# A change to a kernel

A Trainium2 kernel in raw Bass. Each change is traced through the code before it is run; then its result is given, and at the end why.

## The inputs

From the reference program:

~~~python
D_MODEL = 1024
BATCH = 1
SEQ = 256
DEPTH = 2
HEAD_DIM = 64
N_HEADS = D_MODEL // HEAD_DIM
SB_HEADS = N_HEADS // 4
DIL_HEADS = N_HEADS - SB_HEADS
DIL_PATTERNS = ((128, 1), (512, 4), (2048, 16))
DIL_GROUP_HEADS = DIL_HEADS // len(DIL_PATTERNS)
OUT_WIDTH = (SB_HEADS + DIL_GROUP_HEADS) * HEAD_DIM
BLOCK = 128
N_BUCKETS = 32
MAX_DISTANCE = 2048
D_FF = 2816
RWKV_HEAD = 64
RWKV_HEADS = D_MODEL // RWKV_HEAD
D_DECAY_LORA = 64
D_AAA_LORA = 64
D_GATE_LORA = 160
NORM_EPS = 1e-6
GN_EPS = 64e-5
NEG_INF = -1e30
N_EVEN = (DEPTH + 1) // 2
N_ODD = DEPTH // 2
D_PLE = 256
D_POOL = 512
D_CONV = D_MODEL - D_POOL
POOL_WINDOWS = (2, 4, 8, 16)
N_POOL_GROUPS = len(POOL_WINDOWS)
POOL_GROUP_DIM = D_POOL // N_POOL_GROUPS
CONV_WIDTH = 31
D_IN_PROJ = D_POOL + 2 * D_CONV
D_FF_DENSE = 2816
N_EXPERTS = 8
TOP_K = 2
D_FF_EXPERT = 3584
N_DENSE = (DEPTH + 1) // 2
N_MOE = DEPTH // 2
DEEPNORM_ALPHA = (2.0 * DEPTH) ** 0.25
DEEPNORM_BETA = (8.0 * DEPTH) ** -0.25
def setup_inputs(seed=0):
    out = dict(first_inputs(seed))
    for name, value in second_inputs(seed + 1).items():
        if name != "x":
            out[name + "_2"] = value
    return out
def setup_inputs(seed=0):
    import zlib
    import numpy as np
    out = dict(_drawn_inputs(seed))
    spreads = {}
    factors = {'attn_q_norm': 7.901,
     'attn_k_norm': 7.716,
     'rw_w1': 8.0,
     'rw_w2': 8.0,
     'rw_a2': 2.903,
     'rw_kk': 80.579,
     'rw_lnx_b': 8.0,
     'pool_scale_2': 23.347,
     'conv_b_2': 6.582,
     'conv_ln_g_2': 27.573,
     'conv_ln_b_2': 29.994}
    for name, (base, spread) in spreads.items():
        noise = np.random.default_rng([zlib.crc32(name.encode()), seed]).standard_normal(out[name].shape)
        drawn = base * np.exp(spread * noise) if base else spread * noise
        out[name] = __import__('jax').numpy.asarray(drawn.astype(out[name].dtype))
    for name, factor in factors.items():
        out[name] = (out[name] * factor).astype(out[name].dtype)
    return out
~~~

## The kernel

This version passes the check below. Parts that the changes do not touch are left out, as marked.

~~~python
from contextlib import ExitStack
import numpy as np
# ... lines 3 to 8 stand in the diff
P = 128
D = 1024
T = 256
KT = D // P
TT = T // P
D_FF = 2816
D_FF_EXPERT = 3584
N_EXPERTS = 8
CHUNK = 256
UNIT = KT * CHUNK
HEAD = 64
# ... lines 20 to 22 left out
N_GROUPS = len(DIL_PATTERNS)
GROUP_HEADS = DIL_HEADS // N_GROUPS
# ... lines 25 to 31 left out
PAD_CONV = CONV_WIDTH - 1
# ... lines 33 to 39 stand in the diff
    ("rw_kk", KT), ("rw_ka", KT), ("rw_rk", KT), ("rw_lnx_g", KT), ("rw_lnx_b", KT),
    ("attn_q_norm", 1), ("attn_k_norm", 1), ("pool_scale_2", 8), ("conv_w_2", 2 * CONV_WIDTH * 4),
# ... lines 42 to 44 left out
PARAM_AT = {}
# ... lines 46 to 53 left out
CONST_AT = {}
# ... lines 55 to 58 left out
N_LOGIT = P + 2 * P
def constant_arrays():
    row, col = np.arange(P)[:, None], np.arange(P)[None, :]
    c = np.zeros((P, N_CONST), np.float32)
    def put(name, value):
        at = CONST_AT[name]
# ... lines 65 to 76 left out
    before = (row < col).astype(np.float32)
# ... lines 78 to 88 left out
    upto = (same & (row <= col)).astype(np.float32)
# ... lines 90 to 99 left out
    return {"consts": c, "stick_mask": stick, "dilated_mask": dil, "rwkv_masks": rw,
            "inverse_count": np.ascontiguousarray(count), "expert_rows": pick.reshape(N_EXPERTS, -1)}
def bucket_of_distance():
# ... lines 103 to 108 stand in the diff
    def wait(self, *tokens):
        for token in tokens:
            if token is None:
                continue
            semaphore, value = token
            if self.waited.get(id(semaphore), 0) < value:
                self.waited[id(semaphore)] = value
                self.handle.wait_ge(semaphore, value)
    def counts(self, instruction):
        instruction.then_inc(self.semaphore, 1)
        self.count += 1
# ... lines 120 to 139 stand in the diff
        mean = sb("mean", T)
        bank = [ctx.enter_context(nc.psum_tensor(f"bank{i}", [P, 512], F32)) for i in range(8)]
        pe = Engine(nc.tensor, sem("pe_done"))
        dve = Engine(nc.vector, sem("dve_done"))
# ... lines 144 to 150 stand in the diff
        def load_small(engine, dst, src):
# ... lines 152 to 166 stand in the diff
            at = CONST_AT[name]
            return const[:, at:at + dict(CONSTS)[name]]
        ident, ones, head_ones, later = con("ident"), con("ones"), con("head_ones"), con("later")
        def blk(tile, k, w=T):
            return tile[:, k * w:(k + 1) * w]
        free = [None] * 8
        turn = [0]
        def next_bank():
            turn[0] += 1
            i = 4 + turn[0] % 4
            pe.wait(free[i])
            return i
        def mm(dst, lhsT, rhs, start, stop, shared=False):
            return nc.tensor.matmul(dst, lhsT, rhs, start=start, stop=stop, skip_group_check=shared)
        params_in = load_small(act, param[:, :], dram["params"])
        consts_in = load_small(act, const[:, :], dram["consts"])
        x_in = load_small(act, x[:, :], dram["x"])
# ... lines 184 to 190 stand in the diff
                if square:
                    act.wait(source_tokens[k], state["sq_read"])
                    token = act.counts(nc.scalar.activation(blk(sq, k), blk(source, k), ACT.Square))
                    pe.wait(token)
                    piece = blk(sq, k)
                else:
                    pe.wait(source_tokens[k])
                    piece = blk(source, k)
# ... lines 199 to 203 left out
        def reciprocal_std(b, done, n, eps):
            act.wait(done, dve.now())
            t = act.counts(nc.scalar.activation(std[:, :], bank[b][:, 0:T], ACT.Sqrt, bias=con(eps), scale=1.0 / n))
# ... lines 207 to 219 stand in the diff
            t = act.counts(nc.scalar.mul(mean[:, :], bank[b][:, 0:T], 1.0 / (n_k * P)))
            free[b] = t
            dve.wait(t)
            centred = [dve.counts(nc.vector.tensor_tensor(blk(z, k), blk(z, k), mean[:, :], ALU.subtract))
                       for k in range(n_k)]
            b, done = feature_mean(centred, z, n_k, ones, True)
# ... lines 226 to 299 stand in the diff
            for c in range(KT):
                dve.wait(done[c // 2])
                t = dve.counts(nc.vector.scalar_tensor_tensor(
                    blk(x, c), bank[c // 2][:, (c % 2) * T:(c % 2 + 1) * T], scale, blk(x, c),
                    ALU.mult, ALU.add))
# ... lines 305 to 314 stand in the diff
                             blk(src, k), k == 0, k == KT - 1)
# ... lines 316 to 321 stand in the diff
            bias = arena[:, 3 * A:3 * A + GROUP_HEADS * N_GROUPS * N_LOGIT]
            at = 3 * A + GROUP_HEADS * N_GROUPS * N_LOGIT
            dmask = arena[:, at:at + N_GROUPS * N_LOGIT]
            at += N_GROUPS * N_LOGIT
            smask = arena[:, at:at + N_LOGIT]
# ... lines 327 to 333 stand in the diff
            smask_in = load_small(act, smask, dram["stick_mask"])
# ... lines 335 to 340 left out
            def to_sbuf(tile, block, b, done):
                act.wait(done)
                t = act.counts(nc.scalar.copy(tile[:, block * T:(block + 2) * T], bank[b][:, :]))
# ... lines 344 to 364 stand in the diff
                i = norm_at[0] % 2
# ... lines 366 to 368 left out
                dve.wait(token, norm_read[i])
                piece = blk(tile, block)
# ... lines 371 to 375 left out
                act.wait(done, dve.now())
                t = act.counts(nc.scalar.activation(s_s, bank[b][:, 0:T], ACT.Sqrt, bias=con("eps_rms"),
                                                    scale=1.0 / HEAD))
# ... lines 379 to 381 left out
                dve.wait(t)
# ... lines 383 to 399 stand in the diff
            for i in range(3):
# ... lines 401 to 406 left out
            merged_tokens = []
            for h in range(SB_HEADS):
                rows = slice(HEAD * (h % 2), HEAD * (h % 2) + HEAD)
# ... lines 410 to 459 left out
            for j in range(GROUP_HEADS):
# ... lines 461 to 532 left out
                act.wait(done)
# ... lines 534 to 551 stand in the diff
            A = KT * T
            r, kx, v, ld, a, g = (arena[:, i * A:(i + 1) * A] for i in range(6))
# ... lines 554 to 560 stand in the diff
            xx3 = xx.rearrange("p (k t) -> p k t", k=KT)
            dve.wait(*h_tokens)
            dve.wait(pe.now(), act.now())
# ... lines 564 to 567 left out
            def mixed(which, i):
                dve.wait(xm_read[i])
                return [dve.counts(nc.vector.scalar_tensor_tensor(
                    blk(xm[i], k), blk(xx, k), col("rw_mix", which * KT + k), blk(xn, k), ALU.mult, ALU.add))
# ... lines 572 to 578 stand in the diff
                xm_read[i] = done
# ... lines 580 to 588 left out
            n_in, w_in = take("lora_in", 0, P, 2 * KT * HEAD)
            n_out, w_out = take("lora_out", 0, HEAD, 2 * D)
            lt = {}
            for i, (tokens, src, func) in enumerate(((tok_w, xm[1], ACT.Tanh), (tok_a, xm[0], ACT.Copy))):
                b = next_bank()
                for k in range(KT):
                    pe.wait(tokens[k])
# ... lines 596 to 605 left out
            for i, (dst, offset) in enumerate(((ld, "rw_w0"), (a, "rw_a0"))):
                pe.wait(lt[i])
                for c in range(0, KT, 2):
# ... lines 609 to 615 left out
                    for j in range(2):
                        t = act.counts(nc.scalar.activation(blk(dst, c + j), bank[b][:, j * T:(j + 1) * T],
                                                            ACT.Sigmoid, bias=col(offset, c + j), scale=1.0))
# ... lines 619 to 625 stand in the diff
            n, w = take("gate_out", 0)
            pe.wait(t)
            for c in range(0, KT, 2):
# ... lines 629 to 636 left out
                t = act.counts(nc.scalar.copy(g[:, c * T:(c + 2) * T], bank[b][:, :]))
# ... lines 638 to 648 stand in the diff
                     ("Ti", T), ("TiT", T), ("X", T), ("Xs", P), ("U", P), ("S", P), ("WC", 4)]
            assert sum(n for name, n in names if name not in elsewhere) <= slot_cols
            final = [None] * KT
            def pair(kt, slot):
                at = 6 * A + slot * slot_cols
# ... lines 654 to 688 left out
                act.wait(dve.now())
# ... lines 690 to 697 left out
                pe.wait(dve.now(), free[b1])
# ... lines 699 to 881 left out
            while queue or running:
                for slot in range(2):
                    if slot not in running and queue:
                        running[slot] = pair(queue.pop(0), slot)
                    if slot in running and next(running[slot], "end") == "end":
                        del running[slot]
# ... lines 888 to 894 stand in the diff
                                                           bank[b][:, j * T:(j + 1) * T], ALU.add))
                    tokens.append(t)
                free[b] = t
            return tokens
        def pool_conv_mixer(layer, x_tokens):
            A = KT * T
            UP = T + PAD_POOL
            VP = T + PAD_CONV
            at = [0]
            def piece(n):
                at[0] += n
                return arena[:, at[0] - n:at[0]]
            up, s_a, s_b = piece(4 * UP), piece(4 * UP), piece(4 * UP)
            vp, val = piece(4 * VP), piece(4 * T)
            y = piece(4 * T)
            cat = piece(A)
# ... lines 911 to 913 left out
            gate = piece(4 * T)
            act.wait(pe.now(), dve.now(), pool.now())
# ... lines 916 to 918 left out
            pool.wait(pe.now(), dve.now(), act.now())
# ... lines 920 to 935 stand in the diff
                dve.wait(t, t_val)
                for j in range(2):
                    g = 2 * u + j
# ... lines 939 to 945 stand in the diff
# ... lines 946 to 949 left out
            for i, w in enumerate(POOL_WINDOWS):
                half = w // 2
                dst = spare[i]
# ... lines 953 to 978 left out
            cat_tok = [None] * KT
            pe.wait(t)
            for u in range(2):
                b = next_bank()
                for j in range(2):
                    g = 2 * u + j
                    ins = mm(bank[b][:, j * T:(j + 1) * T], w[:, g * P:(g + 1) * P], blk(dd, g), True, True)
                done = pe.counts(ins)
# ... lines 987 to 1022 stand in the diff
                    z_tok.append(dve.counts(nc.vector.scalar_tensor_tensor(
# ... lines 1024 to 1026 left out
        def norm_to_x(z, z_tok, gain, bias, layer):
            def finish(k):
                t = dve.counts(nc.vector.scalar_tensor_tensor(blk(z, k), blk(z, k), col(gain, layer * KT + k),
                                                              rstd[:, :], ALU.mult, ALU.mult))
# ... lines 1031 to 1037 stand in the diff
                dve.wait(done[c // 2])
# ... lines 1039 to 1042 left out
        def router(x_tokens):
            A = KT * T
            rows = arena[0:N_EXPERTS, 0:N_EXPERTS * P]
# ... lines 1046 to 1048 left out
            act.wait(pe.now(), dve.now(), pool.now())
# ... lines 1050 to 1053 left out
            for tt in range(TT):
                for k in range(KT):
                    pe.wait(x_tokens[k])
# ... lines 1057 to 1103 left out
        def per_layer_gate(layer, x_tokens):
            A = KT * T
# ... lines 1106 to 1124 stand in the diff
                dve.wait(t, p_done)
# ... lines 1126 to 1128 left out
            dve.wait(t, pe.now())
            return [dve.counts(nc.vector.tensor_tensor(blk(x, k), blk(x, k), blk(prod, k), ALU.add))
                    for k in range(KT)]
        def store(x_tokens):
            nat = arena[:, 0:TT * D]
            act.wait(pe.now(), dve.now(), pool.now())
            for tt in range(TT):
                for half in range(2):
                    b = next_bank()
                    for i in range(4):
                        k = 4 * half + i
                        pe.wait(x_tokens[k])
# ... lines 1141 to 1148 left out
            nc.scalar.dma_start(out.rearrange("(s p) d -> p s d", p=P),
                                nat.rearrange("p (s d) -> p s d", s=TT)).then_inc(out_written, 16)
            act.wait((out_written, 16))
        names1 = ("ffn_w_gate", "ffn_w_up", "ffn_w_down")
        FFN_UNITS = D_FF // CHUNK
# ... lines 1154 to 1193 stand in the diff
    return np.ascontiguousarray(w.transpose(0, 3, 2, 1, 4)).reshape(-1, P, UNIT)
# ... lines 1195 to 1200 left out
def lay_out(inp):
# ... lines 1202 to 1204 left out
    cols = []
# ... lines 1206 to 1221 left out
    d["lora_in"] = np.concatenate([k_tiles(inp["rw_w1"]), k_tiles(inp["rw_a1"])], axis=1)[None]
# ... lines 1223 to 1232 left out
    rows = []
    for j in range(GROUP_HEADS):
        for tile in range(TT):
            dist = tile * P + np.arange(P)[:, None] - np.arange(P * (tile + 1))[None, :]
            at = bucket[np.maximum(dist, 0)]
# ... lines 1238 to 1241 left out
def kernel(**inputs):
# ... lines 1243 to 1245 left out
    nc = bacc.Bacc("TRN2", target_bir_lowering=False, num_devices=1)
# ... lines 1247 to 1252 stand in the diff
~~~

## The check

Each version is built for the chip and then run in the instruction-level simulator with its race detector on. The run must end, and the outputs must be finite and agree with the reference within bounds. A version can fail by a data race, a semaphore race, a deadlock, NaN or inf, wrong values, a read of memory that it has not written, or a refusal by the build. The simulator fills memory that was never written with NaN and refuses most reads of bytes that still belong to an earlier tile.

## Change 1, to the kernel above

~~~diff
--- before.py
+++ after.py
@@ -3,6 +3,7 @@
 import concourse.bass as bass
 from concourse import mybir
 F32 = mybir.dt.float32
+F32R = mybir.dt.float32r
 ALU = mybir.AluOpType
 ACT = mybir.ActivationFunctionType
 AX_X = mybir.AxisListType.X
@@ -33,7 +34,10 @@
 POOL_WINDOWS = (2, 4, 8, 16)
 PAD_POOL = 16
 ALPHA = 4.0 ** 0.25
-RING = 8
+ARENA = 23296
+RAW_SLOTS = 3
+HALVES = 4
+HALF = UNIT // 2
 LEVELS = (2, 4, 8, 16, 32)
 PARAMS = [
     ("ffn_norm", 4 * KT), ("mix_norm", 2 * KT), ("rw_mix", 6 * KT), ("rw_w0", KT), ("rw_a0", KT),
@@ -103,6 +107,42 @@
     d = np.arange(T)
     large = 16 + (np.log(np.maximum(d, 1) / 16.0) / np.log(MAX_DISTANCE / 16.0) * 16).astype(np.int64)
     return np.where(d < 16, d, np.minimum(large, N_BUCKETS - 1))
+def stream_order():
+    order = []
+    def several(name, first, n, split=True):
+        order.extend((name, i, split) for i in range(first, first + n))
+    def ffn(gate, up, down, first, n):
+        for i in range(n + 1):
+            if i < n:
+                order.extend([(gate, first + i, True), (up, first + i, True)])
+            if i > 0:
+                order.append((down, first + i - 1, True))
+    n_ffn, n_expert = D_FF // CHUNK, D_FF_EXPERT // CHUNK
+    ffn("ffn_w_gate", "ffn_w_up", "ffn_w_down", 0, n_ffn)
+    several("attn_w_in", 0, 12)
+    several("attn_w_out", 0, 2)
+    ffn("ffn_w_gate", "ffn_w_up", "ffn_w_down", n_ffn, n_ffn)
+    ffn("ffn_w_gate", "ffn_w_up", "ffn_w_down", 2 * n_ffn, n_ffn)
+    for name in ("rw_wr", "rw_wk", "rw_wv"):
+        several(name, 0, 4, False)
+    for name in ("lora_in", "lora_out", "gate_in", "gate_out"):
+        several(name, 0, 1, False)
+    several("rw_wo", 0, 4, False)
+    ffn("ffn_w_gate", "ffn_w_up", "ffn_w_down", 3 * n_ffn, n_ffn)
+    for layer in range(2):
+        several("w_in_2", 6 * layer + 2, 4)
+        several("w_in_2", 6 * layer, 2)
+        several("pool_w_2", layer, 1, False)
+        several("conv_pw_2", layer, 1)
+        several("w_out_2", 4 * layer, 4)
+        if layer == 0:
+            ffn("dense_w1_2", "dense_w3_2", "dense_w2_2", 0, n_ffn)
+        else:
+            for e in range(N_EXPERTS):
+                ffn("exp_w1_2", "exp_w3_2", "exp_w2_2", e * n_expert, n_expert)
+        several("ple_w_2", layer, 1)
+        several("ple_gate_w_2", 4 * layer, 4)
+    return order
 class Engine:
     def __init__(self, handle, semaphore):
         self.handle, self.semaphore, self.count, self.waited = handle, semaphore, 0, {}
@@ -120,20 +160,22 @@
         return self.semaphore, self.count
     def now(self):
         return (self.semaphore, self.count) if self.count else None
-def kernel_body(nc, dram, out):
+def kernel_body(nc, dram, out, stop=None):
     with ExitStack() as ctx:
-        def sb(name, cols):
-            return ctx.enter_context(nc.sbuf_tensor(name, [P, cols], F32))
+        def sb(name, cols, dtype=F32):
+            return ctx.enter_context(nc.sbuf_tensor(name, [P, cols], dtype))
         def sem(name):
             return ctx.enter_context(nc.semaphore(name))
-        ring = sb("weight_ring", RING * UNIT)
+        raw = sb("raw_weights", RAW_SLOTS * UNIT)
+        w_hi, w_lo = sb("weights_hi", HALVES * HALF, F32R), sb("weights_lo", HALVES * HALF, F32R)
+        s_hi, s_lo = sb("source_hi", KT * T, F32R), sb("source_lo", KT * T, F32R)
+        h_hi, h_lo = sb("hidden_hi", 4 * T, F32R), sb("hidden_lo", 4 * T, F32R)
         x = sb("x_T", KT * T)
         xn = sb("normed_T", KT * T)
         sq = sb("squares", KT * T)
-        arena = sb("arena", 12 * KT * T)
+        arena = sb("arena", ARENA)
         param = sb("params", N_PARAM)
         const = sb("consts", N_CONST)
-        h_buf = sb("hidden", 4 * T)
         act_buf = sb("activated", 4 * T)
         std = sb("std", T)
         rstd = sb("rstd", T)
@@ -144,7 +186,9 @@
         act = Engine(nc.scalar, sem("act_done"))
         pool = Engine(nc.gpsimd, sem("pool_done"))
         sp = Engine(nc.sync, sem("sp_done"))
-        slot_landed = [sem(f"slot_landed{i}") for i in range(RING)]
+        slot_landed = [sem(f"slot_landed{i}") for i in range(RAW_SLOTS)]
+        split_ready = sem("split_ready")
+        split_read = sem("split_read")
         small_landed = sem("small_landed")
         out_written = sem("out_written")
         small_count = [0]
@@ -152,15 +196,64 @@
             engine.handle.dma_start(dst, src).then_inc(small_landed, 16)
             small_count[0] += 16
             return small_landed, small_count[0]
-        units = []
+        stream = stream_order()
+        halves = [(n, s) for n, (_, _, split) in enumerate(stream) if split for s in range(2)]
+        raw_read = [None] * len(stream)
+        position = {"unit": 0, "half": 0, "split": 0, "limit": len(halves)}
+        def landed(n):
+            return slot_landed[n % RAW_SLOTS], 16 * (n // RAW_SLOTS + 1)
         def take(name, i=0, rows=P, cols=UNIT):
-            n = len(units)
-            units.append([dram[name][i, 0:rows, 0:cols], rows, cols, None])
-            pe.wait((slot_landed[n % RING], 16 * (n // RING + 1)))
-            at = (n % RING) * UNIT
-            return n, ring[0:rows, at:at + cols]
+            n = position["unit"]
+            position["unit"] += 1
+            assert stream[n] == (name, i, False), (stream[n], name, i)
+            pe.wait(landed(n))
+            at = (n % RAW_SLOTS) * UNIT
+            return n, raw[0:rows, at:at + cols]
         def give_back(n, token):
-            units[n][3] = token
+            raw_read[n] = token
+        def split_ahead(upto):
+            while position["split"] < min(upto, position["limit"]):
+                j = position["split"]
+                n, part = halves[j]
+                src = raw[:, (n % RAW_SLOTS) * UNIT + part * HALF:(n % RAW_SLOTS) * UNIT + (part + 1) * HALF]
+                at = slice((j % HALVES) * HALF, (j % HALVES + 1) * HALF)
+                act.wait(landed(n))
+                if j >= HALVES:
+                    act.wait((split_read, j - HALVES + 1))
+                t = act.counts(nc.scalar.copy(w_hi[:, at], src))
+                dve.wait(t)
+                nc.vector.tensor_tensor(w_lo[:, at], src, w_hi[:, at].bitcast(F32), ALU.subtract)\
+                    .then_inc(split_ready, 1)
+                if part == 1:
+                    raw_read[n] = (split_ready, j + 1)
+                position["split"] += 1
+        def take_half(name, i, part):
+            j = position["half"]
+            position["half"] += 1
+            if part == 1:
+                position["unit"] += 1
+            n, p = halves[j]
+            assert (stream[n], p) == ((name, i, True), part), (stream[n], p, name, i, part)
+            split_ahead(j + HALVES)
+            pe.wait((split_ready, j + 1))
+            at = slice((j % HALVES) * HALF, (j % HALVES + 1) * HALF)
+            return w_hi[:, at], w_lo[:, at]
+        def half_read(ins):
+            ins.then_inc(split_read, 1)
+            return split_read, position["half"]
+        def mm3(dst, w, at, src, src_at, start, stop, shared, moving_weights=False):
+            for i, (a, b) in enumerate(((0, 0), (0, 1), (1, 0))):
+                lhsT, rhs = (src[b][:, src_at], w[a][:, at]) if moving_weights else (w[a][:, at], src[b][:, src_at])
+                ins = mm(dst, lhsT, rhs, start and i == 0, stop and i == 2, shared)
+            return ins
+        source = (s_hi, s_lo)
+        hidden = (h_hi, h_lo)
+        def split_block(pair, k, piece, token):
+            act.wait(token, state["source_read"] if pair is source else None)
+            t = act.counts(nc.scalar.copy(blk(pair[0], k), piece))
+            dve.wait(t)
+            return dve.counts(nc.vector.tensor_tensor(blk(pair[1], k), piece, blk(pair[0], k).bitcast(F32),
+                                                      ALU.subtract))
         def col(name, i=0, rows=P):
             return param[0:rows, PARAM_AT[name] + i:PARAM_AT[name] + i + 1]
         def con(name):
@@ -184,7 +277,7 @@
         small_in = x_in
         for e in (pe, dve, act, pool):
             e.wait(small_in)
-        state = {"xn_read": None, "sq_read": None}
+        state = {"sq_read": None, "source_read": None}
         def feature_mean(source_tokens, source, n_k, matrix, square):
             b = next_bank()
             for k in range(n_k):
@@ -207,13 +300,16 @@
             free[b] = t
             dve.wait(t)
             return dve.counts(nc.vector.reciprocal(rstd[:, :], std[:, :]))
-        def rms_norm(x_tokens, gain, first):
+        def rms_norm(x_tokens, gain, first, split=True):
             b, done = feature_mean(x_tokens, x, KT, ones, True)
             r = reciprocal_std(b, done, D, "eps_rms")
-            dve.wait(r, state["xn_read"])
-            return [dve.counts(nc.vector.scalar_tensor_tensor(
+            dve.wait(r)
+            tokens = [dve.counts(nc.vector.scalar_tensor_tensor(
                 blk(xn, k), blk(x, k), col(gain, first + k), rstd[:, :], ALU.mult, ALU.mult))
                 for k in range(KT)]
+            if split:
+                tokens = [split_block(source, k, blk(xn, k), tokens[k]) for k in range(KT)]
+            return tokens
         def layer_norm(z, z_tokens, n_k, write):
             b, done = feature_mean(z_tokens, z, n_k, ones, False)
             act.wait(done, dve.now())
@@ -226,74 +322,69 @@
             r = reciprocal_std(b, done, n_k * P, "eps_ln")
             dve.wait(r)
             return [write(k) for k in range(n_k)]
-        def down(n, w, i_h, h_tokens, c_first, c_last):
+        h_read = [None, None]
+        def down(name, i, h_half, h_tokens, first, last):
             done = [None] * 4
-            for c in range(KT):
-                for b in range(2):
-                    pe.wait(h_tokens[b])
-                    if c_first and b == 0 and c % 2 == 0:
+            for b in range(2):
+                w = take_half(name, i, b)
+                pe.wait(h_tokens[b])
+                for c in range(KT):
+                    start = first and b == 0 and c % 2 == 0
+                    if start:
                         pe.wait(free[c // 2])
-                    start = c_first and b == 0 and c % 2 == 0
-                    ins = mm(bank[c // 2][:, (c % 2) * T:(c % 2 + 1) * T],
-                             w[:, b * D + c * P:b * D + (c + 1) * P], blk(h_buf, 2 * i_h + b),
-                             start, c_last and b == 1, True)
-                if c == KT - 1 or (c_last and c % 2):
-                    done[c // 2] = pe.counts(ins)
-            give_back(n, done[3])
+                    at = (2 * h_half + b) * T
+                    ins = mm3(bank[c // 2][:, (c % 2) * T:(c % 2 + 1) * T], w, slice(c * P, (c + 1) * P),
+                              hidden, slice(at, at + T), start, last and b == 1, True)
+                    if last and b == 1 and c % 2 and c < KT - 1:
+                        done[c // 2] = pe.counts(ins)
+                done[3] = half_read(ins)
+            h_read[h_half] = done[3]
             return done
-        h_read = [None, None]
-        def gated_ffn(src, src_tokens, names, first_unit, n_chunks, scale=None, begin=True, end=True):
+        def gated_ffn(src_tokens, names, first_unit, n_chunks, scale=None, begin=True, end=True):
             gate_name, up_name, down_name = names
             waiting = None
-            done = None
             for i in range(n_chunks):
-                half = i % 2
-                bs = [4 + 2 * half, 5 + 2 * half]
+                side = i % 2
+                bs = [4 + 2 * side, 5 + 2 * side]
+                both = [None, None]
                 for part, name in ((0, gate_name), (1, up_name)):
-                    n, w = take(name, first_unit + i)
-                    for b in range(2):
-                        if part == 0:
-                            pe.wait(free[bs[b]])
-                        for k in range(KT):
-                            pe.wait(src_tokens[k])
-                            ins = mm(bank[bs[b]][:, part * T:(part + 1) * T],
-                                     w[:, k * CHUNK + b * P:k * CHUNK + (b + 1) * P], blk(src, k),
-                                     k == 0, k == KT - 1)
-                        if part == 1:
-                            token = pe.counts(ins)
-                            if b == 0:
-                                first_done = token
-                            else:
-                                both_done = (first_done, token)
-                    give_back(n, None)
-                    last_n = n
-                    if part == 0:
-                        gate_n = n
-                give_back(gate_n, both_done[1])
-                give_back(last_n, both_done[1])
+                    for s in range(2):
+                        w = take_half(name, first_unit + i, s)
+                        for b in range(2):
+                            if part == 0 and s == 0:
+                                pe.wait(free[bs[b]])
+                            for k4 in range(KT // 2):
+                                k = s * KT // 2 + k4
+                                pe.wait(src_tokens[k])
+                                ins = mm3(bank[bs[b]][:, part * T:(part + 1) * T], w,
+                                          slice(k4 * CHUNK + b * P, k4 * CHUNK + (b + 1) * P),
+                                          source, slice(k * T, (k + 1) * T), k == 0, k == KT - 1, False)
+                            if part == 1 and s == 1 and b == 0:
+                                both[0] = pe.counts(ins)
+                        token = half_read(ins)
+                both[1] = token
+                state["source_read"] = token
                 h_tokens = []
                 for b in range(2):
-                    j = 2 * half + b
-                    act.wait(both_done[b], dve_read_act[j])
-                    t = act.counts(nc.scalar.activation(blk(act_buf, j), bank[bs[b]][:, 0:T], ACT.Silu))
-                    dve.wait(t, h_read[half])
-                    t = dve.counts(nc.vector.tensor_tensor(blk(h_buf, j), blk(act_buf, j),
-                                                           bank[bs[b]][:, T:2 * T], ALU.mult))
-                    dve_read_act[j] = t
+                    j = 2 * side + b
+                    piece = blk(act_buf, j)
+                    act.wait(both[b], dve_read_act[j])
+                    t = act.counts(nc.scalar.activation(piece, bank[bs[b]][:, 0:T], ACT.Silu))
+                    dve.wait(t)
+                    t = dve.counts(nc.vector.tensor_tensor(piece, piece, bank[bs[b]][:, T:2 * T], ALU.mult))
                     free[bs[b]] = t
                     if scale is not None:
                         dve.wait(t)
-                        t = dve.counts(nc.vector.tensor_tensor(blk(h_buf, j), blk(h_buf, j), scale, ALU.mult))
+                        t = dve.counts(nc.vector.tensor_tensor(piece, piece, scale, ALU.mult))
+                    act.wait(h_read[side])
+                    t = split_block(hidden, j, piece, t)
+                    dve_read_act[j] = t
                     h_tokens.append(t)
                 if waiting is not None:
-                    n, w = take(down_name, first_unit + i - 1)
-                    done = down(n, w, (i - 1) % 2, waiting, begin and i == 1, False)
-                    h_read[(i - 1) % 2] = done[3]
+                    done = down(down_name, first_unit + i - 1, (i - 1) % 2, waiting, begin and i == 1, False)
                 waiting = h_tokens
-            n, w = take(down_name, first_unit + n_chunks - 1)
-            done = down(n, w, (n_chunks - 1) % 2, waiting, begin and n_chunks == 1, end)
-            h_read[(n_chunks - 1) % 2] = done[3]
-            return done
+            return down(down_name, first_unit + n_chunks - 1, (n_chunks - 1) % 2, waiting,
+                        begin and n_chunks == 1, end)
         dve_read_act = [None] * 4
         def add_residual(done, scale, base=None, dst=None):
             tokens = []
@@ -305,10 +396,10 @@
                 free[c // 2] = t
                 tokens.append(t)
             return tokens
-        def project_T(name, i, src, src_tokens, n_blocks=2):
+        def project_raw(name, i, src, src_tokens):
             n, w = take(name, i)
             b = next_bank()
-            for j in range(n_blocks):
+            for j in range(2):
                 for k in range(KT):
                     pe.wait(src_tokens[k])
                     ins = mm(bank[b][:, j * T:(j + 1) * T], w[:, k * CHUNK + j * P:k * CHUNK + (j + 1) * P],
@@ -316,6 +407,37 @@
             done = pe.counts(ins)
             give_back(n, done)
             return b, done
+        def project_T(name, i, src_tokens, tokens_first=False):
+            b = next_bank()
+            for s in range(2):
+                w = take_half(name, i, s)
+                for j in range(2):
+                    for k4 in range(KT // 2):
+                        k = s * KT // 2 + k4
+                        pe.wait(src_tokens[k])
+                        at = slice(k4 * CHUNK + j * P, k4 * CHUNK + (j + 1) * P)
+                        src_at = slice(k * T, (k + 1) * T)
+                        if tokens_first:
+                            at = slice(k4 * CHUNK, (k4 + 1) * CHUNK)
+                            src_at = slice(k * T + j * P, k * T + (j + 1) * P)
+                        ins = mm3(bank[b][:, j * T:(j + 1) * T], w, at, source, src_at,
+                                  k == 0 and j == 0, k == KT - 1, True, tokens_first)
+                done = half_read(ins)
+            state["source_read"] = done
+            return b, done
+        def row_product(name, i, pair, first_block, tokens, first, last):
+            for s in range(2):
+                w = take_half(name, i, s)
+                pe.wait(tokens[s])
+                for c in range(KT):
+                    start = first and s == 0 and c % 2 == 0
+                    if start:
+                        pe.wait(free[c // 2])
+                    at = (first_block + s) * T
+                    ins = mm3(bank[c // 2][:, (c % 2) * T:(c % 2 + 1) * T], w, slice(c * P, (c + 1) * P),
+                              pair, slice(at, at + T), start, last and s == 1, True)
+                done = half_read(ins)
+            return done
         def attention(src_tokens, x_tokens):
             A = KT * T
             Q, K, V = arena[:, 0:A], arena[:, A:2 * A], arena[:, 2 * A:3 * A]
@@ -327,7 +449,7 @@
             at += N_LOGIT
             merged = arena[:, at:at + 4 * T]
             at += 4 * T
-            work = arena[:, at:12 * A]
+            work = arena[:, at:ARENA]
             act.wait(pe.now(), dve.now(), pool.now())
             bias_in = load_small(act, bias, dram["rel_bias"])
             dmask_in = load_small(act, dmask, dram["dilated_mask"])
@@ -344,21 +466,12 @@
                 free[b] = t
                 return t
             def v_unit(i, block):
-                n, w = take("attn_w_in", i)
-                b = next_bank()
-                for tt in range(TT):
-                    for k in range(KT):
-                        pe.wait(src_tokens[k])
-                        ins = mm(bank[b][:, tt * T:(tt + 1) * T], xn[:, k * T + tt * P:k * T + (tt + 1) * P],
-                                 w[:, k * CHUNK:(k + 1) * CHUNK], k == 0, k == KT - 1)
-                done = pe.counts(ins)
-                give_back(n, done)
+                b, done = project_T("attn_w_in", i, src_tokens, True)
                 act.wait(done)
                 for tt in range(TT):
                     t = act.counts(nc.scalar.copy(V[:, tt * D + block * T:tt * D + (block + 1) * T],
                                                   bank[b][:, tt * T:(tt + 1) * T]))
                 free[b] = t
-                state["xn_read"] = done
                 return t
             norm_at = [0]
             def head_norm(tile, block, token, gain):
@@ -383,17 +496,17 @@
                 return dve.counts(nc.vector.scalar_tensor_tensor(piece, piece, col(gain), s_r,
                                                                  ALU.mult, ALU.mult))
             norm_read = [None, None]
-            b, done = project_T("attn_w_in", 0, xn, src_tokens)
+            b, done = project_T("attn_w_in", 0, src_tokens)
             sq_ready = to_sbuf(Q, 0, b, done)
-            b, done = project_T("attn_w_in", 1, xn, src_tokens)
+            b, done = project_T("attn_w_in", 1, src_tokens)
             sk_ready = to_sbuf(K, 0, b, done)
             sv_ready = v_unit(2, 0)
             raw = {}
             for i in range(3):
-                b, done = project_T("attn_w_in", 3 + i, xn, src_tokens)
+                b, done = project_T("attn_w_in", 3 + i, src_tokens)
                 raw["q", i] = to_sbuf(Q, 2 + 2 * i, b, done)
             for i in range(3):
-                b, done = project_T("attn_w_in", 6 + i, xn, src_tokens)
+                b, done = project_T("attn_w_in", 6 + i, src_tokens)
                 raw["k", i] = to_sbuf(K, 2 + 2 * i, b, done)
                 for j in range(2):
                     ready["q", 2 * i + j] = head_norm(Q, 2 + 2 * i + j, raw["q", i], "attn_q_norm")
@@ -534,18 +647,10 @@
                 t = act.counts(nc.scalar.copy(merged[rows, block * T:(block + 1) * T], o_bank[rows, 0:T]))
                 free[ob] = t
                 merged_tokens.append(t)
+            m_tok = [split_block(source, k, blk(merged, k), merged_tokens[2 * k + 1]) for k in range(4)]
             for u in range(2):
-                n, w = take("attn_w_out", u)
-                pe.wait(*merged_tokens[4 * u:4 * u + 4])
-                pe.wait(*free[0:4])
-                for c in range(KT):
-                    for i in range(2):
-                        start = u == 0 and i == 0 and c % 2 == 0
-                        ins = mm(bank[c // 2][:, (c % 2) * T:(c % 2 + 1) * T],
-                                 w[:, i * D + c * P:i * D + (c + 1) * P], blk(merged, 2 * u + i),
-                                 start, u == 1 and i == 1, True)
-                done = pe.counts(ins)
-                give_back(n, done)
+                done = row_product("attn_w_out", u, source, 2 * u, m_tok[2 * u:2 * u + 2], u == 0, u == 1)
+            state["source_read"] = done
             return add_residual([done] * 4, 1.0)
         dil_read = [None, None]
         def rwkv(h_tokens):
@@ -554,7 +659,7 @@
             xx = arena[:, 6 * A:7 * A]
             xm = [arena[:, 7 * A:8 * A], arena[:, 8 * A:9 * A]]
             lora = arena[:, 9 * A:9 * A + 4 * T]
-            masks = arena[:, 12 * A - 11 * P:12 * A]
+            masks = arena[:, ARENA - 11 * P:ARENA]
             act.wait(pe.now(), dve.now(), pool.now())
             masks_in = load_small(act, masks, dram["rwkv_masks"])
             h3 = xn[:, :].rearrange("p (k t) -> p k t", k=KT)
@@ -572,7 +677,7 @@
                     for k in range(KT)]
             def full(name, i, tokens, dst):
                 for u in range(4):
-                    b, done = project_T(name, u, xm[i], tokens)
+                    b, done = project_raw(name, u, xm[i], tokens)
                     act.wait(done)
                     t = act.counts(nc.scalar.copy(dst[:, 2 * u * T:(2 * u + 2) * T], bank[b][:, :]))
                     free[b] = t
@@ -619,7 +724,7 @@
                     free[b] = t
             give_back(n_out, done)
             da_ready = t
-            b, done = project_T("gate_in", 0, xm[1], tok_g)
+            b, done = project_raw("gate_in", 0, xm[1], tok_g)
             act.wait(done)
             t = act.counts(nc.scalar.activation(lora[:, 2 * T:4 * T], bank[b][:, :], ACT.Sigmoid))
             free[b] = t
@@ -638,11 +743,10 @@
                 free[b] = t
             give_back(n, done)
             g_ready = t
-            state["xn_read"] = pe.now()
             for e in (pe, dve, act, pool):
                 e.wait(pe.now(), dve.now(), act.now(), pool.now(), masks_in)
             y_out = r
-            slot_cols = (12 * A - 11 * P - 6 * A) // 2
+            slot_cols = (ARENA - 11 * P - 6 * A) // 2
             elsewhere = {"Ti": (xn, 0), "TiT": (xn, T), "X": (xn, 2 * T), "BH": (xn, 3 * T), "sc": (sq, 0)}
             names = [("kk", T), ("tmp", T), ("bonus", T), ("cum", T), ("grow", T), ("ar", 2 * T), ("bt", T),
                      ("kt", T), ("hat", T), ("BH", T), ("KH", T), ("VN", T), ("sc", 4 * T), ("lev", 5 * T),
@@ -888,7 +992,7 @@
             act.wait(pe.now(), dve.now(), pool.now())
             tokens = []
             for u in range(4):
-                b, done = project_T("rw_wo", u, y_out, final)
+                b, done = project_raw("rw_wo", u, y_out, final)
                 for j in range(2):
                     dve.wait(done)
                     t = dve.counts(nc.vector.tensor_tensor(blk(x, 2 * u + j), blk(x, 2 * u + j),
@@ -920,16 +1024,15 @@
             for q in (up3, a3, b3):
                 zeroed = pool.counts(nc.gpsimd.memset(q[:, :, 0:PAD_POOL], 0.0))
             zeroed = pool.counts(nc.gpsimd.memset(vp3[:, :, 0:PAD_CONV], 0.0))
-            src = x
             w_in = "w_in_2"
             for u in range(2):
-                b, done = project_T(w_in, 6 * layer + 2 + u, src, x_tokens)
+                b, done = project_T(w_in, 6 * layer + 2 + u, x_tokens)
                 act.wait(done)
                 t_val = act.counts(nc.scalar.copy(val[:, 2 * u * T:(2 * u + 2) * T], bank[b][:, :]))
                 free[b] = t_val
             v_tok = []
             for u in range(2):
-                b, done = project_T(w_in, 6 * layer + 4 + u, src, x_tokens)
+                b, done = project_T(w_in, 6 * layer + 4 + u, x_tokens)
                 act.wait(done)
                 t = act.counts(nc.scalar.activation(gate[:, 2 * u * T:(2 * u + 2) * T], bank[b][:, :], ACT.Sigmoid))
                 free[b] = t
@@ -939,7 +1042,7 @@
                     v_tok.append(dve.counts(nc.vector.tensor_tensor(vp3[:, g, PAD_CONV:VP], blk(val, g), blk(gate, g),
                                                                     ALU.mult)))
             for u in range(2):
-                b, done = project_T(w_in, 6 * layer + u, src, x_tokens)
+                b, done = project_T(w_in, 6 * layer + u, x_tokens)
                 act.wait(done, zeroed)
                 t = act.counts(nc.scalar.copy(up3[:, 2 * u:2 * u + 2, PAD_POOL:UP],
                                               bank[b][:, :].rearrange("p (g t) -> p g t", g=2)))
@@ -987,36 +1090,38 @@
                 act.wait(done)
                 for j in range(2):
                     g = 2 * u + j
-                    cat_tok[g] = act.counts(nc.scalar.activation(blk(cat, g), bank[b][:, j * T:(j + 1) * T], ACT.Copy,
-                                                                 scale=col("pool_scale_2", layer * 4 + g)))
-                free[b] = cat_tok[g]
+                    t = act.counts(nc.scalar.activation(blk(cat, g), bank[b][:, j * T:(j + 1) * T], ACT.Copy,
+                                                        scale=col("pool_scale_2", layer * 4 + g)))
+                    cat_tok[g] = split_block(source, g, blk(cat, g), t)
+                free[b] = t
             give_back(n, done)
             def finish(g):
                 t = dve.counts(nc.vector.scalar_tensor_tensor(blk(y, g), blk(y, g),
                                                               col("conv_ln_g_2", layer * 4 + g), rstd[:, :],
                                                               ALU.mult, ALU.mult))
                 act.wait(t)
-                return act.counts(nc.scalar.activation(blk(y, g), blk(y, g), ACT.Silu,
-                                                       bias=col("conv_ln_b_2", layer * 4 + g), scale=1.0))
+                t = act.counts(nc.scalar.activation(blk(y, g), blk(y, g), ACT.Silu,
+                                                    bias=col("conv_ln_b_2", layer * 4 + g), scale=1.0))
+                return split_block(source, 4 + g, blk(y, g), t)
             y_tok = layer_norm(y, y_tok, 4, finish)
-            n, w = take("conv_pw_2", layer)
-            for u in range(2):
-                b = next_bank()
-                for j in range(2):
-                    c = 2 * u + j
-                    for k in range(4):
+            bs = [next_bank(), next_bank()]
+            for half in range(2):
+                w = take_half("conv_pw_2", layer, half)
+                for c in range(4):
+                    for k2 in range(2):
+                        k = 2 * half + k2
                         pe.wait(y_tok[k])
-                        ins = mm(bank[b][:, j * T:(j + 1) * T], w[:, k * 512 + c * P:k * 512 + (c + 1) * P],
-                                 blk(y, k), k == 0, k == 3)
-                done = pe.counts(ins)
-                act.wait(done)
-                cat_tok[4 + 2 * u] = cat_tok[5 + 2 * u] = act.counts(
-                    nc.scalar.copy(cat[:, (4 + 2 * u) * T:(6 + 2 * u) * T], bank[b][:, :]))
-                free[b] = cat_tok[4 + 2 * u]
-            give_back(n, done)
+                        at = k2 * 512 + c * P
+                        ins = mm3(bank[bs[c // 2]][:, (c % 2) * T:(c % 2 + 1) * T], w, slice(at, at + P), source,
+                                  slice((4 + k) * T, (5 + k) * T), k == 0 and c % 2 == 0, k == 3, True)
+                done = half_read(ins)
+            state["source_read"] = done
+            for c in range(4):
+                t = split_block(source, 4 + c, bank[bs[c // 2]][:, (c % 2) * T:(c % 2 + 1) * T], done)
+                cat_tok[4 + c] = free[bs[c // 2]] = t
             z_tok = []
             for u in range(4):
-                b, done = project_T("w_out_2", 4 * layer + u, cat, cat_tok)
+                b, done = project_T("w_out_2", 4 * layer + u, cat_tok)
                 dve.wait(done)
                 for j in range(2):
                     c = 2 * u + j
@@ -1031,7 +1136,9 @@
                 act.wait(t)
                 return act.counts(nc.scalar.activation(blk(x, k), blk(z, k), ACT.Identity,
                                                        bias=col(bias, layer * KT + k), scale=1.0))
-            return layer_norm(z, z_tok, KT, finish)
+            return split_x(layer_norm(z, z_tok, KT, finish))
+        def split_x(tokens):
+            return [split_block(source, k, blk(x, k), tokens[k]) for k in range(KT)]
         def deep_residual(done, z):
             z_tok = []
             for c in range(KT):
@@ -1106,19 +1213,13 @@
             pT, gate, prod = arena[:, 0:2 * T], arena[:, A:2 * A], arena[:, 2 * A:3 * A]
             act.wait(pe.now(), dve.now(), pool.now())
             p_in = load_small(act, pT, dram["p_2"][layer])
-            n, w = take("ple_w_2", layer)
-            pe.wait(p_in)
-            pe_tok = []
-            pe.wait(*free[0:4])
-            for c in range(KT):
-                for i in range(2):
-                    ins = mm(bank[c // 2][:, (c % 2) * T:(c % 2 + 1) * T], w[:, i * D + c * P:i * D + (c + 1) * P],
-                             blk(pT, i), i == 0, i == 1)
-            p_done = pe.counts(ins)
-            give_back(n, p_done)
+            act.wait(h_read[0], h_read[1])
+            p_tok = [split_block(hidden, i, blk(pT, i), p_in) for i in range(2)]
+            p_done = row_product("ple_w_2", layer, hidden, 0, p_tok, True, True)
+            h_read[0] = p_done
             prods = []
             for u in range(4):
-                b, done = project_T("ple_gate_w_2", 4 * layer + u, x, x_tokens)
+                b, done = project_T("ple_gate_w_2", 4 * layer + u, x_tokens)
                 act.wait(done)
                 t = act.counts(nc.scalar.activation(gate[:, 2 * u * T:(2 * u + 2) * T], bank[b][:, :], ACT.Sigmoid))
                 free[b] = t
@@ -1154,40 +1255,56 @@
         EXP_UNITS = D_FF_EXPERT // CHUNK
         def half_ffn(which, tokens):
             n_tok = rms_norm(tokens, "ffn_norm", which * KT)
-            done = gated_ffn(xn, n_tok, names1, which * FFN_UNITS, FFN_UNITS)
-            state["xn_read"] = done[3]
+            done = gated_ffn(n_tok, names1, which * FFN_UNITS, FFN_UNITS)
             return add_residual(done, 0.5)
         def network():
             tokens = [small_in] * KT
             tokens = half_ffn(0, tokens)
+            if stop == "ffn0":
+                return tokens
             n_tok = rms_norm(tokens, "mix_norm", 0)
             tokens = attention(n_tok, tokens)
+            if stop == "attn":
+                return tokens
             tokens = half_ffn(1, tokens)
             tokens = half_ffn(2, tokens)
-            n_tok = rms_norm(tokens, "mix_norm", KT)
+            if stop == "ffn2":
+                return tokens
+            n_tok = rms_norm(tokens, "mix_norm", KT, False)
             tokens = rwkv(n_tok)
-            tokens = half_ffn(3, tokens)
+            if stop == "rwkv":
+                return tokens
+            tokens = split_x(half_ffn(3, tokens))
             for layer in range(2):
                 z, z_tok = pool_conv_mixer(layer, tokens)
                 tokens = norm_to_x(z, z_tok, "ln1_g_2", "ln1_b_2", layer)
+                if stop == f"mix{layer}":
+                    return tokens
                 z = arena[:, 8 * KT * T:9 * KT * T]
                 if layer == 0:
-                    done = gated_ffn(x, tokens, ("dense_w1_2", "dense_w3_2", "dense_w2_2"), 0, FFN_UNITS)
+                    done = gated_ffn(tokens, ("dense_w1_2", "dense_w3_2", "dense_w2_2"), 0, FFN_UNITS)
                 else:
                     wide = router(tokens)
                     for e in range(N_EXPERTS):
-                        done = gated_ffn(x, tokens, ("exp_w1_2", "exp_w3_2", "exp_w2_2"), e * EXP_UNITS, EXP_UNITS,
+                        done = gated_ffn(tokens, ("exp_w1_2", "exp_w3_2", "exp_w2_2"), e * EXP_UNITS, EXP_UNITS,
                                          blk(wide, e), e == 0, e == N_EXPERTS - 1)
                 z_tok = deep_residual(done, z)
                 tokens = norm_to_x(z, z_tok, "ln2_g_2", "ln2_b_2", layer)
                 tokens = per_layer_gate(layer, tokens)
+                if stop == f"layer{layer}":
+                    return tokens
+                if layer == 0:
+                    tokens = split_x(tokens)
             return tokens
         store(network())
-        for n, (src, rows, cols, _) in enumerate(units):
-            if n >= RING:
-                sp.wait(units[n - RING][3])
-            at = (n % RING) * UNIT
-            nc.sync.dma_start(ring[0:rows, at:at + cols], src).then_inc(slot_landed[n % RING], 16)
+        for n in range(max(position["unit"], halves[position["split"] - 1][0] + 1)):
+            name, i, _ = stream[n]
+            if n >= RAW_SLOTS:
+                sp.wait(raw_read[n - RAW_SLOTS])
+            src = dram[name][i]
+            rows, cols = src.shape
+            at = (n % RAW_SLOTS) * UNIT
+            nc.sync.dma_start(raw[0:rows, at:at + cols], src).then_inc(slot_landed[n % RAW_SLOTS], 16)
 def column_units(w):
     w = np.asarray(w)
     w = w.reshape(-1, KT, P, w.shape[-1] // CHUNK, CHUNK)
@@ -1247,6 +1364,7 @@
     dram = {name: nc.dram_tensor(f"in_{name}", a.shape, mybir.dt.from_np(a.dtype), kind="ExternalInput").ap()
             for name, a in arrays.items()}
     out = nc.dram_tensor("out", (T, D), F32, kind="ExternalOutput").ap()
-    kernel_body(nc, dram, out)
+    kernel_body(nc, dram, out, stop=STOP)
     result = run_bass_kernel_spmd(nc, [{f"in_{name}": a for name, a in arrays.items()}], core_ids=[0])
     return result.results[0]["out"].reshape(1, T, D)
+STOP = None
~~~

### Trace

1. Hunks, in order.
- Constants: `F32R`; `RING` goes; `ARENA = 23296`, `RAW_SLOTS = 3`, `HALVES = 4`, `HALF = 1024`.
- `stream_order()`: a fixed list of weight units, each marked split or raw.
- Buffers: `raw`, `w_hi/w_lo`, `s_hi/s_lo`, `h_hi/h_lo` replace `ring` and `h_buf`; arena shrinks by 1280 columns.
- Semaphores: three `slot_landed`, plus `split_ready` (DVE) and `split_read` (PE).
- `split_ahead`, `take_half`, `half_read`, `mm3`, `split_block` are added; the body of `take` is rewritten.
- `rms_norm`, `down`, `gated_ffn`, `project_T`, `row_product` run on split operands; `xn_read` is removed.
- Attention, rwkv, pool/conv, per-layer gate are rewired; rwkv keeps raw weights through `project_raw`.
- The SP loop follows `stream`.

2. Space. Fixed columns: raw 6144, w 8192, s 4096, h 2048, x/xn/sq 6144, arena 23296, act_buf 1024, std/rstd/mean 768, together 51712, or 206848 bytes per partition. Usable is about 208 KiB, so about 1,500 columns remain for params and consts. Their sizes stand partly in lines left out; the total cannot be formed. Nothing printed exceeds it.

3. Arena fits? rwkv: slot_cols = (23296 − 1408 − 12288)/2 = 4800. Names outside `elsewhere`: five T = 1280, ar 512, bt/kt/hat 768, KH/VN 512, lev 1280, Xs/U/S 384, WC 4, together 4740. The assert holds. Attention's `work` starts at 13312 and has 9984 columns; its use is left out.

4. Weight halves, first trips. `take_half` with j=0 calls `split_ahead(4)`: halves 0..3, units 0 and 1. ACT does `act.wait(landed(n))`, copies into w_hi, DVE subtracts into w_lo and increments `split_ready`. PE waits `(split_ready, 1)`. For j=1, half 4 goes into position 0 after `act.wait((split_read, 1))`, which PE's `half_read` gave on half 0. DVE's read of the old w_hi precedes PE's read through `split_ready`, so the rewrite is ordered.

5. Is a raw slot refilled too early? `raw_read[n] = (split_ready, j + 1)` at part 1; DVE's subtract follows ACT's copy through `dve.wait(t)`. SP waits on it before unit n+3. That line orders the refill.

6. PSUM flags. In `down`, start falls only on c even, b=0, i=0; c odd finds its bits cleared and overwrites, then adds. The Trainium skill's PSUM page states that first_mm clears the bank's bits and a later flagless matmul overwrites where clear. `project_T` starts at k=0, j=0 only, the same idiom. In `gated_ffn` the part 1 start clears bits after part 0 has finished. Values are sound.

7. Does dropping `xn_read` leave xn open? The next `rms_norm` write follows `dve.wait(r)`, behind ACT's Sqrt, behind PE's `feature_mean` completion; earlier PE and ACT readers of xn precede those in order. Ordered.

8. `split_block` on source: `act.wait(token, state["source_read"])` covers PE's reads; each consumer sets `source_read`. Hidden: `act.wait(h_read[side])` precedes it. act_buf is held by `dve_read_act`. These hold.

9. Which halves may be split ahead? `halves` contains only entries with `split` true, so neighbours in `halves` need not be neighbours in `stream`. `position["limit"]` is `len(halves)`, and no printed line changes it. Can `split_ahead` jump across raw units that need ACT first?

10. Indices. An ffn has 33 units: ffn0 0..32, attention 33..46, ffn1 47..79, ffn2 80..112. Raw units follow: rw_wr/wk/wv 113..124, lora and gate 125..128, rw_wo 129..132. ffn3 begins at unit 133. Units 0..112 are all split, so half 225 is unit 112 part 1 and half 226 is unit 133 part 0.

11. End of ffn2. Unit 111 is down 9 and unit 112 down 10. `take_half` for j=223 (unit 111, part 1) calls `split_ahead(227)`, which emits half 226: `act.wait(landed(133))`, slot 133 % 3 = 1, value 16·(44+1) = 720. This goes on ACT's queue there, before anything of rwkv.

12. Who gives 720? SP's DMA for unit 133, in stream order after 113..132. SP at unit 116 does `sp.wait(raw_read[113])`, the token of `give_back` in `project_raw("rw_wr", 0)`. PE gets there after `pe.wait(src_tokens[k])`, tokens of `mixed`, which runs after `dve.wait(*h_tokens)`. Those come from `rms_norm(tokens, "mix_norm", KT, False)`, whose `feature_mean` needs ACT's Square, behind the blocked ACT wait.

13. Could another path release it? Slot 1 receives units 1, 4, ..., 112, 115, 118 and so on. SP can load 113, 114 and 115 from the split tokens of 110, 111 and 112, all of whose halves are emitted before half 226. Unit 115 gives slot 1 the value 16·(38+1) = 624, below 720. SP then stops at 116. ACT's wait sits in its own stream and is not skipped; DVE also stands at the wait for the copy's token. The cycle ACT → SP → PE → DVE → ACT is closed on every schedule.

14. Do other raw units do this? Only `pool_w_2` lies between w_in and conv_pw. At the last w_in half the reach is conv_pw both halves and the first of w_out, unit m+3, which needs only `raw_read[m]`. That spot does not block.

15. In the conv tail, `split_block` of PSUM for c=1 lets ACT read a bank while DVE reads c=0 of the same bank, with no wait between them. The bank collision is possible, but lies after rwkv.

16. Weighing: the wait for unit 133 is certain and comes before rwkv; the bank overlap is only reached later, and the space sum is open but shows no excess. The forecast is a deadlock at the end of the third feed-forward, with ACT waiting for a weight unit that SP cannot load until rwkv has run.

Verdict before the run: it deadlocks (chance of passing: 4 in 100).

### Result

The version deadlocked.

~~~text
DeadlockException: Deadlock detected!
simulate(): machine quiescent with 49 timeline(s) still parked — deadlock:
  core 0 I-42300: parked on SemWait { wait: SyncWait { sync_type: semaphore, id: 100, ant_name: Some("pe_done"), wait_mode: sem_ge_imm, wait_value: Some(100), wait_reg: None }, receive_overhead_ns: 0 }
  core 0 I-8148: parked on SemWait { wait: SyncWait { sync_type: semaphore, id: 106, ant_name: Some("slot_landed1"), wait_mode: sem_ge_imm, wait_value: Some(720), wait_reg: None }, receive_overhead_ns: 4 }
  core 0 I-8151: parked on SemWait { wait: SyncWait { sync_type: semaphore, id: 102, ant_name: Some("act_done"), wait_mode: sem_ge_imm, wait_value: Some(503), wait_reg: None }, receive_overhead_ns: 7 }
[cut]
~~~

## Trying a fix

Steps 11 to 13 found this fault. The parked wait for `slot_landed1` at 720 is ACT's `act.wait(landed(133))`; `act_done` at 503 is likely DVE's wait for the blocked copy, and `pe_done` at 100 likely SP's for unit 113. `split_ahead` must stop before untaken raw units.

~~~diff
--- before.py
+++ after.py
@@ -216,4 +216,6 @@
                 j = position["split"]
                 n, part = halves[j]
+                if not all(split for _, _, split in stream[position["unit"]:n]):
+                    break
                 src = raw[:, (n % RAW_SLOTS) * UNIT + part * HALF:(n % RAW_SLOTS) * UNIT + (part + 1) * HALF]
                 at = slice((j % HALVES) * HALF, (j % HALVES + 1) * HALF)
~~~

Half 226 now stays unsplit until unit 133 is the current one, when rwkv's raw units have been taken. The requested half is always emitted, because the slice before it is empty. The guard also delays splitting past `pool_w_2`, without a new wait. No space is added. Rwkv and everything after it run for the first time, including the conv tail where ACT and DVE may read one PSUM bank together; that is the main remaining risk. Chance of passing: 79 in 100.

The patched version failed with a data race.

~~~text
PsumBankConflict: PSUM bank conflict (core 0): DVE READ(bank4) and the earlier Activation READ(bank4) both use PSUM bank 4, partitions 0-31, and nothing orders them: the earlier instruction is Activation instruction #944 and engine DVE is only synchronized with Activation instructions through #943. Two engines may not access one 2048-byte PSUM bank within the same 32-partition quadrant at the same time, reads included and whether or not their bytes overlap (here partitions 0-127 on Activation and 0-127 on DVE): the bank is one single-ported RAM per partition and the hardware does not arbitrate. On trn2 the NEFF runs to completion and NRT reports TRAINIUM_NC_ERROR_TYPE_PSUM_COLLISION (NRT_EXEC_COMPLETED_WITH_ERR, code 1004), a colliding read can return corrupted data and a colliding Activation or DVE write is mostly dropped; measured for every pairing of a PE write, an Activation read or write and a DVE read or write in one block, clean across quadrants and across banks. Order the two with a semaphore wait, or put them on different banks. (neuron-cc's scheduler fences such pairs, in a
~~~

### A second try, on top of the first

The first cause was right and its patch is not named by the new message: the deadlock is gone, and the bank overlap of step 15, which it hid, likely shows now. In the message, DVE reads bank 4 while ordered only behind ACT instruction 943, and ACT's read is number 944. In the conv tail, `split_block` gets a PSUM piece. ACT copies c=0, DVE waits for that copy alone and subtracts from the bank, while ACT already copies c=1 from the other half of `bank[bs[c // 2]]`; c=2 and c=3 repeat it. The change's new tail loop set this off. A repair must keep the two engines' reads apart. Copying through `cat` blocks 4 to 7, as blocks 0 to 3 already do, leaves ACT the only reader.

~~~diff
--- before.py
+++ after.py
@@ -1120,6 +1120,8 @@
             state["source_read"] = done
             for c in range(4):
-                t = split_block(source, 4 + c, bank[bs[c // 2]][:, (c % 2) * T:(c % 2 + 1) * T], done)
-                cat_tok[4 + c] = free[bs[c // 2]] = t
+                act.wait(done)
+                t = act.counts(nc.scalar.copy(blk(cat, 4 + c), bank[bs[c // 2]][:, (c % 2) * T:(c % 2 + 1) * T]))
+                free[bs[c // 2]] = t
+                cat_tok[4 + c] = split_block(source, 4 + c, blk(cat, 4 + c), t)
             z_tok = []
             for u in range(4):
~~~

Only ACT now reads the two conv banks, and each is freed by ACT's last copy, so DVE subtracts from SBUF. `cat` has KT blocks and blocks 4 to 7 held these same values before the change, so no space is added. The mixer's opening wait on DVE covers their reuse in the next layer. The other printed callers of `split_block` pass SBUF pieces. The router, the experts and the per-layer gate are still unrun, with lines left out. Chance of passing: 84 in 100.

The patched version passed the check.

The last run confirms both repairs together in the simulator; the patched version was not run on a chip. The guard cures the deadlock and gives up splitting across untaken raw units, also at `pool_w_2`, which step 14 found not to block. The copy through `cat` cures the bank overlap and gives up splitting the conv output straight from PSUM. The guess that message two meant the conv tail is borne out by the pass.

## Why change 1 failed

The rule comes from the code: a wait queued on ACT must not need a load whose slot is released only after work later in ACT's own stream. Before the change `take` made only PE wait for a weight unit, where the unit was used, so ACT never waited for a weight unit itself. The skill's strict FIFO for ScalarE suggests that a chip would hang too (not run).

The second fault has its own rule, from the Trainium skill's PSUM page: ACT and DVE may not access one bank within the same 32-partition quadrant at once, two reads included and disjoint columns included. A wait for ACT's first copy does not order its next copy against DVE. Before the change `nc.scalar.copy` into `cat` was the only reader of the conv banks. The page gives a collision error and mostly wrong data for colliding readers, so that fault is one of the chip as well.

The trace in hindsight. The cause was reached. Step 11 decided it, with steps 10, 12 and 13, and the recount agrees with them. The first result settles steps 9 and 13, and also the space sum left open in step 2, since the version was built before it deadlocked in the simulator. Step 3's attention work area rested on left-out lines. Step 15's overlap of ACT and DVE in one PSUM bank was hidden behind the deadlock. The first patched version met such an overlap, and the patched version passed once the conv tail was mended, which bears step 15 out.

To carry over. When a prefetch list skips some units of the load stream, compare the stream index it reaches, not its own list index, with the slots free at that moment. Then check that the release of the slot does not depend on work queued after the prefetch's wait. When a helper that uses two engines is handed a PSUM operand, check that their reads of each bank are ordered across its successive calls as well.
